# A change to a kernel

A Trainium2 kernel in Tile for eight cores. Each change is traced through the code before it is run; then its result is given, and at the end why.

## The inputs

From the reference program:

~~~python
D_MODEL = 1024
BATCH = 1
SEQ = 1024
DEPTH = 1
NSA_HEADS = 8
NSA_KV_GROUPS = 2
NSA_HEAD_DIM = 64
CMP_LEN = 32
CMP_STRIDE = 16
CMP_HIDDEN = 128
SLC_LEN = 64
N_SELECT = 16
WINDOW = 512
Q_BLOCK = 128
FORCE_SCORE = 1e4
HGRN_HEADS = 4
HGRN_KEY_DIM = 128
HGRN_VAL_DIM = 128
HGRN_CHUNK = 64
D_FF = -(-8 * D_MODEL // (3 * 256)) * 256
RMS_EPS = 1e-6
NSA_WIDTH = NSA_HEADS * NSA_HEAD_DIM
NSA_KV_WIDTH = NSA_KV_GROUPS * NSA_HEAD_DIM
HGRN_KEY_WIDTH = HGRN_HEADS * HGRN_KEY_DIM
HGRN_VAL_WIDTH = HGRN_HEADS * HGRN_VAL_DIM
MIX_WIDTH = NSA_WIDTH + HGRN_VAL_WIDTH
IN_SIZES = (NSA_WIDTH,) + (NSA_KV_WIDTH,) * 6 + (3 * NSA_HEADS, HGRN_KEY_WIDTH, HGRN_KEY_WIDTH, HGRN_VAL_WIDTH, HGRN_VAL_WIDTH)
IN_WIDTH = sum(IN_SIZES)
kernel_name = 'nsa_hgrn2_hybrid_layer'
_drawn_inputs = setup_float32
def setup_float32(seed: int = 0) -> dict:
    key = jax.random.key(0)
    k = jax.random.split(key, 17)
    f32 = jnp.float32
    dh = NSA_HEAD_DIM
    def nrm(kk, shape, scale):
        return jax.random.normal(kk, shape, f32) * scale
    return {
        'x': nrm(k[0], (BATCH, SEQ, D_MODEL), 1.0),
        'norm_mix': 1.0 + nrm(k[1], (DEPTH, D_MODEL), 0.02),
        'w_in': nrm(k[2], (DEPTH, D_MODEL, IN_WIDTH), D_MODEL ** -0.5),
        'q_norm': 1.0 + nrm(k[3], (DEPTH, dh), 0.02),
        'k_norm': 1.0 + nrm(k[4], (DEPTH, 3, dh), 0.02),
        'cmp_pos_k': nrm(k[5], (DEPTH, CMP_LEN, dh), 0.5),
        'cmp_pos_v': nrm(k[6], (DEPTH, CMP_LEN, dh), 0.5),
        'cmp_k_w1': nrm(k[7], (DEPTH, CMP_LEN * dh, CMP_HIDDEN), (CMP_LEN * dh) ** -0.5),
        'cmp_k_w2': nrm(k[8], (DEPTH, CMP_HIDDEN, dh), CMP_HIDDEN ** -0.5),
        'cmp_v_w1': nrm(k[9], (DEPTH, CMP_LEN * dh, CMP_HIDDEN), (CMP_LEN * dh) ** -0.5),
        'cmp_v_w2': nrm(k[10], (DEPTH, CMP_HIDDEN, dh), CMP_HIDDEN ** -0.5),
        'hgrn_lb_logits': nrm(k[11], (DEPTH + 1, HGRN_KEY_WIDTH), 0.5),
        'hgrn_o_norm': 1.0 + nrm(k[12], (DEPTH, HGRN_VAL_DIM), 0.02),
        'w_out': nrm(k[13], (DEPTH, MIX_WIDTH, D_MODEL), MIX_WIDTH ** -0.5),
        'norm_ffn': 1.0 + nrm(k[14], (DEPTH, D_MODEL), 0.02),
        'w_gate_up': nrm(k[15], (DEPTH, D_MODEL, 2 * D_FF), D_MODEL ** -0.5),
        'w_down': nrm(k[16], (DEPTH, D_FF, D_MODEL), D_FF ** -0.5),
    }
def setup_float32(seed=0):
    import zlib
    import numpy as np
    out = dict(_drawn_inputs(seed))
    spreads = {}
    factors = {'norm_mix': 4.07,
     'q_norm': 8.0,
     'k_norm': 8.0,
     'cmp_pos_k': 2.792,
     'hgrn_o_norm': 7.136,
     'norm_ffn': 13.1,
     'cmp_pos_v': 4.645}
    for name, (base, spread) in spreads.items():
        noise = np.random.default_rng([zlib.crc32(name.encode()), seed]).standard_normal(out[name].shape)
        drawn = base * np.exp(spread * noise) if base else spread * noise
        out[name] = jnp.asarray(drawn.astype(out[name].dtype))
    for name, factor in factors.items():
        out[name] = (out[name] * factor).astype(out[name].dtype)
    return out
def setup_inputs():
    return {k: jnp.asarray(v).astype(jnp.bfloat16) for k, v in setup_float32(0).items()}
~~~

## The kernel

This version passes the check below.

~~~python
import concourse.bass as bass
from concourse import mybir
bf = mybir.dt.bfloat16
f16 = mybir.dt.float16
f32 = mybir.dt.float32
u8 = mybir.dt.uint8
u16 = mybir.dt.uint16
ACT = mybir.ActivationFunctionType
ALU = mybir.AluOpType
AX = mybir.AxisListType
GROUPS = [list(range(8))]
NEG = -1.0e30
EPS = 1e-6
FMIN = 4.5e-5
def input_shard_spec():
    return {
        "x": (None, ("core_a", "core_b", "hbm"), None),
        "hgrn_lb_logits": (None, ("core_a", "core_b")),
        "hgrn_o_norm": (None, "hbm"),
    }
def after(tc, late, early, sync=True):
    cls = mybir.DependencyClass.Sync if sync else mybir.DependencyClass.NoSync
    tc.add_manual_dep(late.ins, early.ins.name, mybir.DependencyInfo(cls, mybir.DependencyReason.DATA), reason="order")
def kernel(tc, ins, outs):
    nc = tc.nc
    V, S, G, T, SP = nc.vector, nc.scalar, nc.gpsimd, nc.tensor, nc.sync
    x = ins["x"][0]
    w_in = ins["w_in"][0].rearrange("(k p) n -> p k n", p=128)
    out = outs[0][0]
    wg_cm = tc.sbuf_pool(name="wgu", bufs=1)
    wpool = wg_cm.__enter__()
    pw_cm = tc.sbuf_pool(name="pwo", bufs=1, side="right")
    pw = pw_cm.__enter__()
    pc_cm = tc.sbuf_pool(name="pc", bufs=1)
    pc = pc_cm.__enter__()
    p0_cm = tc.sbuf_pool(name="p0", bufs=1)
    p0 = p0_cm.__enter__()
    p1_cm = tc.sbuf_pool(name="p1", bufs=1)
    p1 = p1_cm.__enter__()
    psA_cm = tc.psum_pool(name="psA", bufs=2)
    psA = psA_cm.__enter__()
    psW_cm = tc.psum_pool(name="psW", bufs=2)
    psW = psW_cm.__enter__()
    psB_cm = tc.psum_pool(name="psB", bufs=2)
    psB = psB_cm.__enter__()
    def pA(shape, dt=f32):
        return psA.tile(shape, dt, name="pa", tag="pa")
    def pB(shape, dt=f32):
        return psB.tile(shape, dt, name="pb", tag="pb")
    def pW(shape, dt=f32):
        return psW.tile(shape, dt, name="pw", tag="pw")
    wgu = wpool.tile([128, 7, 5632], bf, name="wgu")
    wo = pw.tile([128, 8, 1024], bf, name="wo")
    xs = pc.tile([128, 1024], bf, name="xs")
    SP.dma_start(out=xs[:], in_=x[:, :])
    prm = p1.tile([8, 128], bf, name="prm", offset=3072)
    S.dma_start(out=prm[:], in_=ins["norm_mix"][0].rearrange("(k p) -> k p", p=128))
    prm2 = p1.tile([37, 128], bf, name="prm2", offset=3328)
    V.memset(prm2[:], 1.0)
    wkvp = p1.tile([128, 8, 768], bf, name="wkvp", offset=8192)
    for q in range(2):
        SP.dma_start(out=wkvp[:, 4 * q:4 * q + 4, :], in_=w_in[:, 4 * q:4 * q + 4, 512:1280])
    pid = SP.partition_id()
    g4 = pid // 4
    h2 = pid // 2
    def colseg(dst, off, n):
        return SP.dma_start(out=dst, in_=w_in[:, :, bass.ds(off, n)])
    w5 = p1.tile([128, 8, 128], bf, name="w5", offset=0)
    w1t = p1.tile([128, 8, 64], bf, name="w1t", offset=2048)
    w4 = p1.tile([128, 8, 128], bf, name="w4", offset=6144)
    wkv = p1.tile([128, 32, 128], bf, name="wkv", offset=8192)
    wt = p1.tile([128, 8, 132], bf, name="wt", offset=42048)
    kvcT = p1.tile([128, 8, 128], f16, name="kvcT", offset=18432)
    colseg(w1t[:], pid * 64, 64)
    G.dma_start(out=prm2[0:32, 64:128], in_=ins["cmp_pos_k"][0])
    G.dma_start(out=prm2[0:32, 0:64], in_=ins["cmp_pos_v"][0])
    G.dma_start(out=prm2[32:34, :], in_=ins["hgrn_lb_logits"][:, :])
    G.dma_start(out=prm2[34:35, 0:64], in_=ins["q_norm"][:, :])
    G.dma_start(out=prm2[35:36, :].rearrange("o (a d) -> o a d", a=2), in_=ins["k_norm"][:, 1:3, :])
    G.dma_start(out=prm2[36:37, 0:64], in_=ins["k_norm"][0][0:1, :])
    on_b = p0.tile([128, 64], bf, name="on_b")
    nfb = pc.tile([128, 8], bf, name="nfb")
    wk2 = p0.tile([128, 64], bf, name="wk2")
    wv2 = p0.tile([128, 64], bf, name="wv2")
    def mid_loads(gate):
        for d in (
            colseg(w5[:], h2 * 128 + 1816, 128),
            colseg(w4[:], h2 * 128 + 1304, 128),
        ):
            after(tc, d, gate)
    def late_loads(gate):
        ds = [
            SP.dma_start(out=wkv[64:128], in_=ins["cmp_k_w1"][0].rearrange("(l p) h -> p l h", p=64)),
            SP.dma_start(out=wkv[0:64], in_=ins["cmp_v_w1"][0].rearrange("(l p) h -> p l h", p=64)),
            SP.dma_start(out=wk2[:], in_=ins["cmp_k_w2"][0]),
            SP.dma_start(out=wv2[:], in_=ins["cmp_v_w2"][0]),
            colseg(wt[:, :, 0:64], pid * 64 + 2328, 64),
            colseg(wt[:, :, 64:128], pid * 64 + 2840, 64),
            colseg(wt[:, :, 128:131], pid * 3 + 1280, 3),
            SP.dma_start(out=on_b[:], in_=ins["hgrn_o_norm"][:, :].partition_broadcast(128)),
            SP.dma_start(out=nfb[:], in_=ins["norm_ffn"][0].rearrange("(k p) -> p k", p=128)),
        ]
        wov = ins["w_out"][0]
        wgv = ins["w_gate_up"][0].rearrange("(k p) n -> p k n", p=128)
        for k in range(7):
            ds.append(SP.dma_start(out=wgu[:, k, :], in_=wgv[:, k, :]))
            if k == 5:
                ds.append(SP.dma_start(out=wo[:], in_=wov.rearrange("(k p) n -> p k n", p=128)))
        for q, d in enumerate(ds):
            after(tc, d, gate)
            if q:
                after(tc, d, ds[q - 1], False)
    idb = pc.tile([128, 128], bf, name="idb")
    G.memset(idb[:], 1.0)
    G.affine_select(out=idb[:], in_=idb[:], compare_op=ALU.is_equal, fill=0.0, base=0, pattern=[[-1, 128]], channel_multiplier=1)
    idh = p0.tile([128, 128], f16, name="idh")
    G.tensor_copy(idh[:], idb[:])
    epsc = pc.tile([128, 1], f32, name="epsc")
    V.memset(epsc[:], EPS)
    zt = p0.tile([128, 128], bf, name="zt")
    V.memset(zt[:], 0.0)
    S.preload_act_table_set("natural_log_exp_and_others")
    scr = p0.tile([128, 1024], bf, name="E", tag="E", bufs=5)
    ss = p0.tile([128, 1], f32, name="ss")
    S.activation(scr[:], xs[:], ACT.Square, accum_out=ss[:])
    rx1 = p0.tile([128, 1], f32, name="rx1")
    S.activation(ss[:], ss[:], ACT.Ln, scale=1.0 / 1024, bias=epsc[:])
    rstd = S.activation(rx1[:], ss[:], ACT.Exp, scale=-0.5)
    xh = p0.tile([128, 1024], f16, name="E", tag="E", bufs=5)
    V.tensor_scalar_mul(xh[:], xs[:], rx1[:])
    ptp = pB([128, 8], bf)
    T.transpose(ptp[:], prm[:], idb[0:8, 0:8])
    nmT = pc.tile([128, 8], f32, name="nmT")
    V.tensor_copy(nmT[:], ptp[:])
    xl_ = []
    xT = []
    for a in range(2):
        ptx = pB([128, 4, 128], f16)
        for k in range(4):
            T.transpose(ptx[:, k, :], xh[:, (4 * a + k) * 128:(4 * a + k + 1) * 128], idh[:])
        xl = p0.tile([128, 4, 128], f16, name="E", tag="E", bufs=5)
        V.tensor_tensor(xl[:], ptx[:], nmT[:, 4 * a:4 * a + 4].unsqueeze(2).to_broadcast([128, 4, 128]), ALU.mult)
        xl_.append(xl)
        xT.append(p1.tile([128, 8, 4, 128], f16, name=f"xT{a}", offset=21568 + 8192 * a))
    with tc.collective(replica_groups=GROUPS, shared_outs=[xT[0][:], xT[1][:]], sems=2) as cc:
        incs = []
        for a in range(2):
            incs.append(cc.remote_dma_broadcast_einops(xT[a][:].rearrange("p r k t -> p r (k t)"), xl_[a][:].rearrange("p k t -> p (k t)"), remote_sem=cc.sems[a], repeat="R p f -> S p R f"))
        for a in range(2):
            cc.wait_inc(cc.sems[a], incs[a], acquire=[xT[a][:]])
    mC = p0.tile([128, 128], bf, name="mC")
    V.memset(mC[:], 0.0)
    G.affine_select(out=mC[:], in_=mC[:], compare_op=ALU.is_ge, fill=NEG, base=0, pattern=[[-1, 128]], channel_multiplier=1)
    mE = p0.tile([128, 128], bf, name="mE")
    V.memset(mE[:], 0.0)
    G.affine_select(out=mE[:], in_=mE[:], compare_op=ALU.is_gt, fill=NEG, base=0, pattern=[[1, 128]], channel_multiplier=-1)
    mM = p0.tile([128, 8, 63], bf, name="mM")
    V.memset(mM[:], 0.0)
    G.affine_select(out=mM[:], in_=mM[:], compare_op=ALU.is_ge, fill=NEG, base=-31, pattern=[[128, 8], [-16, 63]], channel_multiplier=1)
    bd = p0.tile([128, 128], bf, name="bd")
    V.memset(bd[:], 0.0)
    V.memset(bd[0:64, 0:64], 1.0)
    V.memset(bd[64:128, 64:128], 1.0)
    mDf = p0.tile([128, 128], f32, name="E", tag="E", bufs=5)
    V.memset(mDf[:], 1.0)
    G.affine_select(out=mDf[:], in_=mDf[:], compare_op=ALU.is_ge, fill=0.0, base=0, pattern=[[1, 128]], channel_multiplier=-1)
    G.affine_select(out=mDf[:], in_=mDf[:], compare_op=ALU.is_ge, fill=0.0, base=0, pattern=[[-16, 8], [0, 16]], channel_multiplier=1)
    mD = p0.tile([128, 128], u8, name="mD")
    G.tensor_copy(mD[:], mDf[:])
    onec = p0.tile([128, 1], f32, name="onec")
    V.memset(onec[:], 1.0)
    qa = p0.tile([128, 1024], f16, name="qa")
    ksa = p0.tile([128, 1024], f16, name="ksa")
    kwa = p0.tile([128, 1024], f16, name="kwa")
    kca = p0.tile([128, 64], f16, name="kca")
    V.memset(qa[64:128, :], 0.0)
    for t, r, n in ((ksa, 0, 1024), (kwa, 1, 1024), (kca, 2, 64)):
        V.memset(t[64:128, :], 1.0)
        G.affine_select(out=t[64:128, :], in_=t[64:128, :], compare_op=ALU.is_equal, fill=0.0, base=-r, pattern=[[0, n]], channel_multiplier=1)
    VV = p0.tile([128, 8, 3, 65], bf, name="VV")
    V.memset(VV[:, :, :, 64:65], 1.0)
    vca = p0.tile([64, 65], bf, name="vca")
    V.memset(vca[:, 64:65], 1.0)
    pkv = pA([128, 1024])
    for k in range(8):
        for lo, hi in ((0, 512), (512, 768)):
            kvm = T.matmul(pkv[:, lo:hi], lhsT=xl_[k // 4][:, k % 4, :], rhs=wkvp[:, k, lo:hi], start=(k == 0), stop=(k == 7))
        if k == 4:
            kvmm = kvm
    kv = pkv[:, 0:768].rearrange("p (b g d) -> p b g d", b=6, g=2)
    ksw = kv[:, 2:6:2]
    sk = p0.tile([128, 2, 2, 64], f32, name="z", tag="z", bufs=3)
    S.activation(sk[:], ksw, ACT.Square)
    rk4 = p0.tile([128, 2, 2], f32, name="rk4")
    V.tensor_reduce(rk4[:], sk[:], axis=AX.X, op=ALU.add)
    S.activation(rk4[:], rk4[:], ACT.Ln, scale=1.0 / 64, bias=epsc[:])
    rstd = S.activation(rk4[:], rk4[:], ACT.Exp, scale=-0.5)
    kn = p1.tile([128, 2, 256], f16, name="kn", offset=20480)
    V.tensor_tensor(kn[:, :, 0:128].rearrange("p g (b d) -> p b g d", b=2), ksw, rk4[:].unsqueeze(3).to_broadcast([128, 2, 2, 64]), ALU.mult)
    S.activation(kn[:, :, 128:192], kv[:, 1], ACT.Copy)
    S.activation(kn[:, :, 192:256], kv[:, 0], ACT.Copy)
    ptp = pB([128, 37], bf)
    T.transpose(ptp[:], prm2[:], idb[0:37, 0:37])
    prT = p0.tile([128, 37], f32, name="prT")
    V.tensor_copy(prT[:], ptp[:])
    pos = p0.tile([128, 32], bf, name="pos")
    V.tensor_copy(pos[:], ptp[:, 0:32])
    V.tensor_scalar_mul(prT[0:64, 34:35], prT[0:64, 34:35], 0.125)
    gn1 = prT[0:64, 34:35]
    gn2 = prT[:, 35:36]
    gn0 = prT[0:64, 36:37]
    pk1 = p0.tile([128, 2, 4, 256], f16, name="z", tag="z", bufs=3)
    pk2 = p0.tile([128, 2, 4, 128], f16, name="E", tag="E", bufs=5)
    V.tensor_copy(pk1[:, :, 0, 128:192].bitcast(bf), kv[:, 3])
    V.tensor_copy(pk1[:, :, 0, 192:256].bitcast(bf), kv[:, 5])
    ptk = pB([128, 4, 128], f16)
    for g in range(2):
        for e in range(2):
            tr = T.transpose(ptk[:, g * 2 + e, :], kn[:, g, e * 128:(e + 1) * 128], idh[:])
    V.tensor_scalar_mul(pk1[:, :, 0, 0:128], ptk[:, 0:4:2, :], gn2)
    S.activation(pk2[:, :, 0, :], ptk[:, 1:4:2, :], ACT.Copy)
    for g in range(2):
        V.tensor_copy(pk1[:, g, 1:4, :], pk1[:, g, 0:1, :].to_broadcast([128, 3, 256]))
        V.tensor_copy(pk2[:, g, 1:4, :], pk2[:, g, 0:1, :].to_broadcast([128, 3, 128]))
    rk1 = p1.tile([128, 8, 256], f16, name="rk1", offset=37952)
    with tc.collective(replica_groups=GROUPS, shared_outs=[rk1[:], kvcT[:]], sems=2) as cc:
        i1 = cc.remote_dma_broadcast_einops(rk1[:].bitcast(u16), pk1[:].rearrange("p g q f -> p (g q) f").bitcast(u16), remote_sem=cc.sems[0], rearrange="R p S f -> S p R f")
        i2 = cc.remote_dma_broadcast_einops(kvcT[:], pk2[:].rearrange("p g q f -> p (g q) f"), remote_sem=cc.sems[1], rearrange="R p S f -> S p R f")
        cc.wait_inc(cc.sems[0], i1, acquire=[rk1[:]])
        cc.wait_inc(cc.sems[1], i2, acquire=[kvcT[:]])
    G.tensor_copy(ksa[0:64, :].rearrange("p (r t) -> p r t", r=8), rk1[0:64, :, 0:128])
    G.tensor_copy(kwa[0:64, :].rearrange("p (r t) -> p r t", r=8), rk1[64:128, :, 0:128])
    vcopy = G.tensor_copy(VV[:, :, 0:2, 0:64], rk1[:, :, 128:256].bitcast(bf).rearrange("p r (b d) -> p r b d", b=2))
    def xr(k, hh):
        return xT[k // 4][:, hh * 4:hh * 4 + 4, k % 4, :]
    gate = []
    def proj_d(w, m):
        ps = pA([128, 1024])
        for k in range(8):
            for hh in range(2):
                mm = T.matmul(ps[:m, hh * 512:(hh + 1) * 512], lhsT=w[:, k, :m], rhs=xr(k, hh), start=(k == 0), stop=(k == 7))
                gate.append(mm)
        return ps
    def proj_h(w):
        ps = pA([128, 1024])
        for hh in range(2):
            for k in range(8):
                T.matmul(ps[:, hh * 512:(hh + 1) * 512], lhsT=w[:, k, :], rhs=xr(k, hh), start=(k == 0), stop=(k == 7))
        return ps
    qexp = []
    def qknorm(ps, m, gain):
        sqt = p0.tile([128, 1024], bf, name="E", tag="E", bufs=5)
        S.activation(sqt[:m], ps[:m], ACT.Square)
        tg = p0.tile([128, 1024], f16, name="tg", tag="tg", bufs=1)
        V.tensor_scalar_mul(tg[:m], ps[:m], gain)
        lnt = p0.tile([128, 1024], f32, name="z", tag="z", bufs=3)
        for hh in range(2):
            hs = slice(hh * 512, (hh + 1) * 512)
            pn = pB([128, 512])
            T.matmul(pn[:m], lhsT=bd[:m, :m], rhs=sqt[:m, hs], start=True, stop=True)
            S.activation(lnt[:m, hs], pn[:m], ACT.Ln, scale=1.0 / 64, bias=epsc[:m])
        rt = p0.tile([128, 1024], f16, name="E", tag="E", bufs=5)
        qexp.append(S.activation(rt[:m], lnt[:m], ACT.Exp, scale=-0.5))
        return tg, rt
    mid_loads(kvmm)
    ps = proj_d(w1t, 64)
    late_loads(gate[8])
    t1, r1 = qknorm(ps, 64, gn1)
    V.tensor_tensor(qa[0:64, :], t1[0:64, :], r1[0:64, :], ALU.mult)
    def compress():
        ph = pB([128, 2])
        for u in range(2):
            p = 64 - 64 * u
            for l in range(32):
                T.matmul(ph[:, u:u + 1], lhsT=wkv[p:p + 64, l, :], rhs=pos[p:p + 64, l:l + 1], start=(l == 0), stop=(l == 31))
        hb = p0.tile([128, 2], f32, name="hb")
        V.tensor_copy(hb[:], ph[:])
        ph = pB([128, 2, 64])
        for u in range(2):
            p = 64 - 64 * u
            for l in range(32):
                T.matmul(ph[:, u, 0:63], lhsT=wkv[p:p + 64, l, :], rhs=kvcT[p:p + 64].rearrange("p r t -> p (r t)")[:, l:l + 993:16], start=(l == 0), stop=(l == 31))
        hx = p0.tile([128, 2, 63], f32, name="hx")
        V.tensor_tensor(hx[:], ph[:, :, 0:63], hb[:].unsqueeze(2).to_broadcast([128, 2, 63]), ALU.add)
        h2t = p0.tile([128, 2, 63], f32, name="h2t")
        V.tensor_tensor(h2t[:], hx[:], hx[:], ALU.mult)
        V.tensor_scalar(h2t[:], h2t[:], 0.044715, 1.0, op0=ALU.mult, op1=ALU.add)
        V.tensor_tensor(h2t[:], h2t[:], hx[:], ALU.mult)
        V.tensor_scalar_max(h2t[:], h2t[:], -26.0)
        S.activation(h2t[:], h2t[:], ACT.Exp, scale=-1.5957691216057308)
        S.activation(h2t[:], h2t[:], ACT.Ln, bias=1.0)
        S.activation(h2t[:], h2t[:], ACT.Exp, scale=-1.0)
        gl = p0.tile([128, 2, 63], f16, name="gl")
        V.tensor_tensor(gl[:], hx[:], h2t[:], ALU.mult)
        pk = pB([128, 2, 64])
        T.matmul(pk[:64, 0, 0:63], lhsT=wk2[:], rhs=gl[:, 0, :], start=True, stop=True)
        T.matmul(pk[:63, 1, :], lhsT=gl[:, 1, :], rhs=wv2[:], start=True, stop=True)
        ksq = p0.tile([64, 63], bf, name="ksq")
        S.activation(ksq[:], pk[:64, 0, 0:63], ACT.Square)
        kg = p0.tile([64, 63], f32, name="kg")
        V.tensor_scalar_mul(kg[:], pk[:64, 0, 0:63], gn0)
        V.tensor_copy(vca[0:63, 0:64], pk[:63, 1, :])
        pn = pB([128, 64])
        T.matmul(pn[:64, 0:63], lhsT=bd[0:64, 0:64], rhs=ksq[:], start=True, stop=True)
        kl = p0.tile([64, 63], f32, name="kl")
        S.activation(kl[:], pn[:64, 0:63], ACT.Ln, scale=1.0 / 64, bias=epsc[:64])
        S.activation(kl[:], kl[:], ACT.Exp, scale=-0.5)
        V.tensor_tensor(kca[0:64, 0:63], kg[:], kl[:], ALU.mult)
    lb = p0.tile([128, 1], f32, name="lb")
    V.tensor_tensor(lb[:], prT[:, 33:34], prT[:, 32:33], ALU.subtract)
    V.tensor_scalar_min(lb[:], lb[:], 42.0)
    S.activation(lb[:], lb[:], ACT.Exp)
    V.tensor_scalar_add(lb[:], lb[:], 1.0)
    V.reciprocal(lb[:], lb[:])
    V.tensor_scalar_max(lb[:], lb[:], FMIN)
    oml = p0.tile([128, 1], f32, name="oml")
    V.tensor_scalar(oml[:], lb[:], -1.0, 1.0, op0=ALU.mult, op1=ALU.add)
    nom = p0.tile([128, 1], f32, name="nom")
    V.tensor_scalar_mul(nom[:], oml[:], -1.0)
    fg = p0.tile([128, 1024], f32, name="fg")
    l1 = p0.tile([128, 1024], f32, name="z", tag="z", bufs=3)
    bx = p0.tile([128, 1025], f32, name="bx")
    G.memset(bx[:, 0:1], 0.0)
    b = bx[:, 1:1025]
    kk = p0.tile([128, 1024], bf, name="kk")
    ps = proj_h(w5)
    for hh in range(2):
        hs = slice(hh * 512, (hh + 1) * 512)
        V.tensor_scalar_max(fg[:, hs], ps[:, hs], -42.0)
        S.activation(fg[:, hs], fg[:, hs], ACT.Exp, scale=-1.0)
        S.activation(l1[:, hs], fg[:, hs], ACT.Ln, bias=1.0)
        S.activation(fg[:, hs], fg[:, hs], ACT.Ln, scale=lb[:], bias=1.0)
        scan = V.tensor_tensor_scan(out=bx[:, 1 + hh * 512:513 + hh * 512], data0=fg[:, hs], data1=l1[:, hs], initial=bx[:, hh * 512:hh * 512 + 1], op0=ALU.add, op1=ALU.subtract)
    hq = p1.tile([128, 1024], f32, name="hq", offset=0)
    sq = p0.tile([128, 1024], bf, name="E", tag="E", bufs=5)
    qq = p0.tile([128, 1024], bf, name="qq")
    ps = proj_h(w4)
    for hh in range(2):
        hs = slice(hh * 512, (hh + 1) * 512)
        V.tensor_scalar_max(hq[:, hs], ps[:, hs], -42.0)
        S.activation(hq[:, hs], hq[:, hs], ACT.Exp, scale=-1.0)
    S.activation(hq[:], hq[:], ACT.Ln, bias=1.0)
    S.activation(sq[:], hq[:], ACT.Exp, scale=-1.0)
    V.tensor_tensor(qq[:], ps[:], sq[:], ALU.mult)
    S.activation(l1[:], l1[:], ACT.Exp, scale=-1.0)
    V.tensor_scalar(kk[:], l1[:], nom[:], oml[:], op0=ALU.mult, op1=ALU.add)
    compress()
    maxm = p0.tile([128, 8, 3], f32, name="maxm")
    negm = p0.tile([128, 8, 3], f16, name="negm")
    def half_max(ps, n, o):
        V.tensor_reduce(o, ps[:, 0:n], axis=AX.X, op=ALU.max)
    rmm = []
    def row_max(g):
        for i in range(4 * g, 4 * g + 4):
            q = qa[:, i * 128:(i + 1) * 128]
            ps = pA([128, 1024]) if g else pW([128, 512])
            nk = (i + 1) * 128
            for lo in range(0, nk, 512):
                hi = min(nk, lo + 512)
                T.matmul(ps[:, lo:hi], lhsT=q, rhs=ksa[:, lo:hi], start=True, stop=(hi != nk))
            mm = T.matmul(ps[:, nk - 128:nk], lhsT=idb[:], rhs=mC[:], start=False, stop=True)
            rmm.append(mm)
            half_max(ps, nk, maxm[:, i, 0:1])
            ps = pA([128, 1024]) if g else pW([128, 512])
            k0 = max(0, i - 4) * 128
            nw = nk - k0
            for lo in range(0, nw, 512):
                hi = min(nw, lo + 512)
                T.matmul(ps[:, lo:hi], lhsT=q, rhs=kwa[:, k0 + lo:k0 + hi], start=True, stop=False)
                if lo == 0 and i >= 4:
                    T.matmul(ps[:, 0:128], lhsT=idb[:], rhs=mE[:], start=False, stop=(hi != nw))
                if hi == nw:
                    T.matmul(ps[:, nw - 128:nw], lhsT=idb[:], rhs=mC[:], start=False, stop=True)
            half_max(ps, nw, maxm[:, i, 1:2])
    def finish_max(g):
        i = 4 * g
        pcm = pB([128, 4, 63])
        for ii in range(4):
            T.matmul(pcm[:, ii, :], lhsT=qa[:, (i + ii) * 128:(i + ii + 1) * 128], rhs=kca[:, 0:63], start=True, stop=False)
            T.matmul(pcm[:, ii, :], lhsT=idb[:], rhs=mM[:, i + ii, :], start=False, stop=True)
        ncm = p0.tile([128, 4], f32, name="ncm", tag="ncm", bufs=2)
        V.tensor_reduce(ncm[:], pcm[:], axis=AX.X, op=ALU.max)
        V.tensor_scalar_max(maxm[:, 4 * g:4 * g + 4, 2], ncm[:], -60000.0)
        V.tensor_scalar_mul(negm[:, 4 * g:4 * g + 4, :], maxm[:, 4 * g:4 * g + 4, :], -1.0)
        pm = pB([128, 512])
        for i in range(4):
            T.matmul(pm[64:67, i * 128:(i + 1) * 128], lhsT=negm[:, 4 * g + i, :], rhs=idh[:], start=True, stop=True)
        V.tensor_copy(qa[64:67, g * 512:(g + 1) * 512], pm[64:67, :])
    row_max(0)
    finish_max(0)
    sg = p0.tile([128, 8, 67], f32, name="sg")
    hg = p0.tile([128, 8, 67], f32, name="hg")
    sgg = p0.tile([128, 8, 64], bf, name="sgg")
    for c0 in range(0, 8, 3):
        n = min(3, 8 - c0)
        pt = pW([128, 3, 131])
        for i in range(n):
            for k in range(8):
                T.matmul(pt[:, i, :], lhsT=xT[k // 4][:, c0 + i, k % 4, :], rhs=wt[:, k, 0:131], start=(k == 0), stop=(k == 7))
        S.activation(VV[:, c0:c0 + n, 2, 0:64], pt[:, 0:n, 0:64], ACT.Copy)
        S.activation(hg[:, c0:c0 + n, :], pt[:, 0:n, 64:131], ACT.Copy)
    G.tensor_scalar_max(hg[:], hg[:], -42.0)
    S.activation(sg[:], hg[:], ACT.Exp, scale=-1.0)
    S.activation(sg[:], sg[:], ACT.Ln, bias=1.0)
    S.activation(sg[:], sg[:], ACT.Exp, scale=-1.0)
    G.tensor_tensor(sgg[:], hg[:, :, 0:64], sg[:, :, 0:64], ALU.mult)
    G.tensor_tensor(sgg[:], sgg[:], on_b[:].unsqueeze(1).to_broadcast([128, 8, 64]), ALU.mult)
    row_max(1)
    finish_max(1)
    mixN = pc.tile([128, 8, 64], bf, name="mixN")
    mixH = pc.tile([128, 8, 66], bf, name="mixH")
    PTc = p0.tile([128, 1024], bf, name="tg", tag="tg", bufs=1)
    pt_off = [37952, 38976, 40000, 41024, 20480] + [21568 + 1024 * q for q in range(12)]
    off = {}
    def scores(g):
        po = pv_zero(g)
        if g == 0:
            bins = [[("s", 0)], [("s", 1), ("s", 3)], [("s", 2), ("w", 2)], [("w", 0)], [("w", 1), ("w", 3)]]
        else:
            bins = [[("s", 0)], [("s", 1)], [("s", 2)], [("s", 3)], [("s", 4)], [("s", 5), ("s", 7)], [("s", 6), ("w", 1)],
                    [("w", 0), ("w", 2)], [("w", 3)], [("w", 4)], [("w", 5), ("w", 7)], [("w", 6)]]
        def seg(br, j):
            lo = max(4 * g, j)
            hi = 4 * g + 4
            if br == "w":
                hi = min(hi, j + 5)
            return lo, hi
        for bi, bn in enumerate(bins):
            ps = pW([128, 512])
            PT = p1.tile([128, 512], bf, name=f"PT{g}_{bi}", offset=pt_off[g * 5 + bi])
            pos = 0
            for br, j in bn:
                lo, hi = seg(br, j)
                n = (hi - lo) * 128
                ka = ksa if br == "s" else kwa
                dg = j >= 4 * g
                ed = br == "w" and hi == j + 5
                T.matmul(ps[:, pos:pos + n], lhsT=ka[:, j * 128:(j + 1) * 128], rhs=qa[:, lo * 128:hi * 128], start=True, stop=not (dg or ed))
                if dg:
                    T.matmul(ps[:, pos:pos + 128], lhsT=mC[:], rhs=idb[:], start=False, stop=not ed)
                if ed:
                    T.matmul(ps[:, pos + n - 128:pos + n], lhsT=mE[:], rhs=idb[:], start=False, stop=True)
                for i in range(lo, hi):
                    off[(br, j, i)] = PT[:, pos + (i - lo) * 128:pos + (i - lo) * 128 + 128]
                pos += n
            S.activation(PT[:, 0:pos], ps[:, 0:pos], ACT.Exp)
            for br, j in bn:
                lo, hi = seg(br, j)
                for i in range(lo, hi):
                    T.matmul(acc(po, g, i, 1 if br == "s" else 2), lhsT=off[(br, j, i)], rhs=VV[:, j, 0 if br == "s" else 1, :], start=False, stop=True, skip_group_check=True)
        pcc = pB([128, 512])
        T.matmul(pcc[:63, :], lhsT=kca[:, 0:63], rhs=qa[:, g * 512:(g + 1) * 512], start=True, stop=False)
        for i in range(4):
            T.matmul(pcc[:63, i * 128:(i + 1) * 128], lhsT=mM[:, 4 * g + i, :], rhs=idb[:], start=False, stop=(i == 3))
        S.activation(PTc[0:63, g * 512:(g + 1) * 512], pcc[:63, :], ACT.Exp)
        for i in range(4 * g, 4 * g + 4):
            T.matmul(acc(po, g, i, 0), lhsT=PTc[0:63, i * 128:(i + 1) * 128], rhs=vca[0:63, :], start=False, stop=True, skip_group_check=True)
        pv_out(g, po)
    def pv_zero(g):
        po = pA([128, 1024])
        for h in range(2):
            T.matmul(po[:, h * 512:h * 512 + 512], lhsT=zt[:], rhs=zt[:].unsqueeze(1).to_broadcast([128, 4, 128]), start=True, stop=False, skip_group_check=True)
        return po
    def acc(po, g, i, br):
        o = (i - 4 * g) // 2 * 512 + (i % 2) * 195 + br * 65
        return po[:, o:o + 65]
    def pv_out(g, po):
        v = po[:].rearrange("p (h x) -> p h x", h=2)[:, :, 0:390].rearrange("p h (i b e) -> p h i b e", i=2, b=3)
        cf = p0.tile([128, 2, 2, 3], f32, name="cf", tag="cf", bufs=2)
        om = p0.tile([128, 2, 2, 3, 64], f32, name="om", tag="om", bufs=1)
        V.tensor_scalar_max(cf[:].unsqueeze(4), v[:, :, :, :, 64:65], 1e-30)
        V.reciprocal(cf[:], cf[:])
        V.tensor_tensor(cf[:], cf[:], sg[:, 4 * g:4 * g + 4, 64:67].rearrange("p (h i) b -> p h i b", h=2), ALU.mult)
        for h in range(2):
            V.tensor_tensor(om[:, h], v[:, h, :, :, 0:64], cf[:, h].unsqueeze(3).to_broadcast([128, 2, 3, 64]), ALU.mult)
            with nc.allow_low_precision(reason="sum of three branches, rounded once for the exchange"):
                V.tensor_reduce(mixN[:, 4 * g + 2 * h:4 * g + 2 * h + 2, :], om[:, h].rearrange("p i b e -> p i e b"), axis=AX.X, op=ALU.add)
    scores(0)
    qh = p1.tile([128, 1024], bf, name="qh", offset=0)
    kh = p1.tile([128, 1024], bf, name="kh", offset=2048)
    ke = p1.tile([128, 1024], bf, name="ke", offset=4096)
    qc = p1.tile([128, 1024], bf, name="qc", offset=6144)
    zi = [0]
    def zsub(view_b, ref, shape_pat, **kw):
        z = p0.tile([128, 1024], f32, name="z", tag="z", bufs=3)
        eng = G
        zi[0] += 1
        zv = z[:].rearrange(shape_pat, **kw)
        after(tc, eng.tensor_tensor(zv, view_b, ref, ALU.subtract), vcopy, False)
        return z
    def bc(ap, shape):
        return ap.to_broadcast(shape)
    b16 = b.rearrange("p (n c) -> p n c", c=16)
    z = zsub(b16, bc(b16[:, :, 7:8], [128, 64, 16]), "p (n c) -> p n c", c=16)
    e = p0.tile([128, 1024], bf, name="E", tag="E", bufs=5)
    S.activation(e[:], z[:], ACT.Exp)
    V.tensor_tensor(qh[:], qq[:], e[:], ALU.mult)
    e = p0.tile([128, 1024], bf, name="E", tag="E", bufs=5)
    S.activation(e[:], z[:], ACT.Exp, scale=-1.0)
    V.tensor_tensor(kh[:], kk[:], e[:], ALU.mult)
    b128 = b.rearrange("p (n c) -> p n c", c=128)
    z = zsub(b128, bc(b128[:, :, 127:128], [128, 8, 128]), "p (n c) -> p n c", c=128)
    e = p0.tile([128, 1024], bf, name="E", tag="E", bufs=5)
    S.activation(e[:], z[:], ACT.Exp, scale=-1.0)
    V.tensor_tensor(ke[:], kk[:], e[:], ALU.mult)
    pk = pB([128, 8, 128], bf)
    for c in range(8):
        T.transpose(pk[:, c, :], ke[:, c * 128:(c + 1) * 128], idb[:])
    ket = p1.tile([128, 8, 128], bf, name="ket", offset=8192)
    V.tensor_copy(ket[:], pk[:])
    s128 = bx[:, 0:1024].rearrange("p (n c) -> p n c", c=128)
    z = zsub(b128, bc(s128[:, :, 0:1], [128, 8, 128]), "p (n c) -> p n c", c=128)
    e = p0.tile([128, 1024], bf, name="E", tag="E", bufs=5)
    S.activation(e[:], z[:], ACT.Exp)
    V.tensor_tensor(qc[:], qq[:], e[:], ALU.mult)
    gd = p0.tile([128, 8], f32, name="gd")
    S.activation(gd[:].unsqueeze(2), z[:].rearrange("p (n c) -> p n c", c=128)[:, :, 127:128], ACT.Exp)
    pr = pB([128, 8, 64])
    for c in range(7):
        T.matmul(pr[:, c, :], lhsT=ket[:, c, :], rhs=VV[:, c, 2, 0:64], start=True, stop=True)
    st = p0.tile([128, 8, 64], f32, name="st")
    sb = p0.tile([128, 8, 64], bf, name="sb")
    V.tensor_copy(st[:, 1, :], pr[:, 0, :])
    G.tensor_copy(sb[:, 1, :], st[:, 1, :])
    for c in range(1, 7):
        V.scalar_tensor_tensor(st[:, c + 1, :], st[:, c, :], gd[:, c:c + 1], pr[:, c, :], op0=ALU.mult, op1=ALU.add)
        G.tensor_copy(sb[:, c + 1, :], st[:, c + 1, :])
    X = {}
    for B in (64, 32, 16):
        n = 512 // B
        bv = b.rearrange("p (n c) -> p n c", c=2 * B)
        z = zsub(bv, bc(bv[:, :, B - 1:B], [128, n, 2 * B]), "p (n c) -> p n c", c=2 * B)
        e = p0.tile([128, 1024], bf, name="E", tag="E", bufs=5)
        hv = lambda t: t[:].rearrange("p (n h c) -> p h n c", h=2, c=B)
        S.activation(hv(e)[:, 1], hv(z)[:, 1], ACT.Exp)
        S.activation(hv(e)[:, 0], hv(z)[:, 0], ACT.Exp, scale=-1.0)
        xl = p1.tile([128, 1024], bf, name=f"xl{B}", offset={64: 10240, 32: 12288, 16: 14336}[B])
        V.tensor_tensor(hv(xl)[:, 1], hv(e)[:, 1], hv(qq)[:, 1], ALU.mult)
        xlast = V.tensor_tensor(hv(xl)[:, 0], hv(e)[:, 0], hv(kk)[:, 0], ALU.mult)
        X[B] = xl
    scores(1)
    rxN = pc.tile([128, 8, 64], bf, name="rxN")
    with tc.collective(replica_groups=GROUPS, shared_outs=[rxN[:]], sems=1) as cc:
        inc = cc.remote_dma_broadcast_einops(rxN[:], mixN[:], remote_sem=cc.sems[0], rearrange="R p S f -> S p R f")
        cc.wait_inc(cc.sems[0], inc, acquire=[rxN[:]])
    at = p0.tile([128, 8, 128], bf, name="E", tag="E", bufs=5)
    for hh in range(2):
        pl = pB([128, 4, 128])
        z0 = T.matmul(pl[:], lhsT=zt[:], rhs=zt[:].unsqueeze(1).to_broadcast([128, 4, 128]), start=True, stop=False, skip_group_check=True)
        after(tc, z0, xlast)
        for c in range(4 * hh, 4 * hh + 4):
            for B in (64, 32, 16):
                for s0 in range(0, 128, 2 * B):
                    T.matmul(pl[s0:s0 + B, c % 4, s0 + B:s0 + 2 * B], lhsT=X[B][:, c * 128 + s0:c * 128 + s0 + B],
                             rhs=X[B][:, c * 128 + s0 + B:c * 128 + s0 + 2 * B], start=False, stop=True, skip_group_check=True)
        ah = at[:, 4 * hh:4 * hh + 4, :]
        S.activation(ah, pl[:], ACT.Copy)
        pd = pB([128, 4, 128])
        for c in range(4 * hh, 4 * hh + 4):
            T.matmul(pd[:, c % 4, :], lhsT=kh[:, c * 128:(c + 1) * 128], rhs=qh[:, c * 128:(c + 1) * 128], start=True, stop=True)
        V.copy_predicated(ah, mD[:].unsqueeze(1).to_broadcast([128, 4, 128]), pd[:])
    po = pB([128, 8, 64])
    for c in range(8):
        T.matmul(po[:, c, :], lhsT=at[:, c, :], rhs=VV[:, c, 2, 0:64], start=True, stop=(c == 0))
        if c:
            T.matmul(po[:, c, :], lhsT=qc[:, c * 128:(c + 1) * 128], rhs=sb[:, c, :], start=False, stop=True)
    V.tensor_tensor(mixH[:, :, 0:64], po[:], sgg[:], ALU.mult)
    osq = p0.tile([128, 8, 64], f32, name="z", tag="z", bufs=3)
    S.activation(osq[:], po[:], ACT.Square)
    V.tensor_reduce(mixH[:, :, 64:66].bitcast(f32), osq[:], axis=AX.X, op=ALU.add)
    rxH = pc.tile([128, 8, 66], bf, name="rxH")
    with tc.collective(replica_groups=GROUPS, shared_outs=[rxH[:]], sems=1) as cc:
        inc = cc.remote_dma_broadcast_einops(rxH[:].bitcast(u16), mixH[:].bitcast(u16), remote_sem=cc.sems[0], rearrange="R p S f -> S p R f")
        cc.wait_inc(cc.sems[0], inc, acquire=[rxH[:]])
    px2 = pA([128, 1024])
    def out_proj(src, k0):
        pt = pB([128, 4, 128], bf)
        for j in range(4):
            T.transpose(pt[:, j, :], src[:, j * 128:(j + 1) * 128], idb[:])
        mT = pc.tile([128, 4, 128], bf, name="mT", tag="mT", bufs=2)
        V.tensor_copy(mT[:], pt[:])
        for hh in range(2):
            for j in range(4):
                T.matmul(px2[:, hh * 512:(hh + 1) * 512], lhsT=mT[:, j, :], rhs=wo[:, k0 + j, hh * 512:(hh + 1) * 512], start=(k0 + j == 0), stop=(k0 + j == 7))
    out_proj(rxN[:].rearrange("p r f -> p (r f)"), 0)
    s4 = pc.tile([128, 4], f32, name="s4")
    sv = rxH[:, :, 64:66].bitcast(f32).rearrange("p (h e) o -> p h (e o)", e=2)
    V.tensor_tensor(s4[:].unsqueeze(2), sv[:, :, 0:1], sv[:, :, 1:2], ALU.add)
    S.activation(s4[:], s4[:], ACT.Ln, scale=1.0 / 128, bias=epsc[:])
    r4 = pc.tile([128, 4], f32, name="r4")
    S.activation(r4[:], s4[:], ACT.Exp, scale=-0.5)
    mn = pc.tile([128, 8, 64], bf, name="mn")
    mnop = V.tensor_tensor(mn[:].rearrange("p (h e) f -> p h e f", e=2), rxH[:, :, 0:64].rearrange("p (h e) f -> p h e f", e=2),
                           r4[:].unsqueeze(2).unsqueeze(3).to_broadcast([128, 4, 2, 64]), ALU.mult)
    out_proj(mn[:].rearrange("p r f -> p (r f)"), 4)
    p1_cm.__exit__(None, None, None)
    p0_cm.__exit__(None, None, None)
    p3_cm = tc.sbuf_pool(name="p3", bufs=1, reuse_waits="tile")
    p3 = p3_cm.__enter__()
    wg7 = p3.tile([128, 5632], bf, name="wg7")
    after(tc, SP.dma_start(out=wg7[:], in_=ins["w_gate_up"][0][896:1024, :]), mnop)
    x2b = p3.tile([128, 1024], bf, name="x2b")
    x2 = p3.tile([128, 1024], f32, name="x2")
    hT = p3.tile([128, 8, 128], bf, name="hT")
    sc2 = p3.tile([128, 1024], bf, name="sc2")
    ss2 = p3.tile([128, 2], f32, name="ss2")
    for hh in range(2):
        hs = slice(hh * 512, (hh + 1) * 512)
        V.tensor_tensor(x2b[:, hs], px2[:, hs], xs[:, hs], ALU.add)
        pt = pB([128, 4, 128], bf)
        for k in range(4):
            T.transpose(pt[:, k, :], x2b[:, hh * 512 + k * 128:hh * 512 + (k + 1) * 128], idb[:])
        V.tensor_tensor(hT[:, 4 * hh:4 * hh + 4, :], pt[:], nfb[:, 4 * hh:4 * hh + 4].unsqueeze(2).to_broadcast([128, 4, 128]), ALU.mult)
    for hh in range(2):
        hs = slice(hh * 512, (hh + 1) * 512)
        V.tensor_tensor(x2[:, hs], px2[:, hs], xs[:, hs], ALU.add)
        S.activation(sc2[:, hs], x2[:, hs], ACT.Square, accum_out=ss2[:, hh:hh + 1])
    sst = p3.tile([128, 1], f32, name="sst")
    V.tensor_tensor(sst[:], ss2[:, 0:1], ss2[:, 1:2], ALU.add)
    rs2 = p3.tile([128, 1], f32, name="rs2")
    S.activation(rs2[:], sst[:], ACT.Ln, scale=1.0 / 1024, bias=epsc[:])
    ex = S.activation(rs2[:], rs2[:], ACT.Exp, scale=-0.5)
    pre = S.preload_act_table(ACT.Silu)
    if pre is not None:
        after(tc, pre, ex, False)
    wd = p3.tile([128, 22, 1024], bf, name="wd")
    wdv = ins["w_down"][0].rearrange("(k p) n -> p k n", p=128)
    for q in range(0, 22, 4):
        after(tc, SP.dma_start(out=wd[:, q:min(22, q + 4), :], in_=wdv[:, q:min(22, q + 4), :]), mnop)
    aT = p3.tile([128, 22, 128], bf, name="aT")
    for c in range(6):
        n = 512 if c < 5 else 256
        ps = pA([128, 2, 512])
        for u in range(2):
            for k in range(8):
                T.matmul(ps[:, u, 0:n], lhsT=hT[:, k, :], rhs=(wgu[:, k, :] if k < 7 else wg7[:])[:, u * 2816 + c * 512:u * 2816 + c * 512 + n], start=(k == 0), stop=(k == 7))
        sl = p3.tile([128, 512], bf, name="sl", tag="sl", bufs=2)
        S.activation(sl[:, 0:n], ps[:, 0, 0:n], ACT.Silu, scale=rs2[:])
        ac = p3.tile([128, 512], bf, name="ac", tag="ac", bufs=2)
        V.scalar_tensor_tensor(ac[:, 0:n], ps[:, 1, 0:n], rs2[:], sl[:, 0:n], op0=ALU.mult, op1=ALU.mult)
        pt = pB([128, 4, 128], bf)
        for q in range(n // 128):
            T.transpose(pt[:, q, :], ac[:, q * 128:(q + 1) * 128], idb[:])
        V.tensor_copy(aT[:, c * 4:c * 4 + n // 128, :], pt[:, 0:n // 128, :])
    for q, (c0, w) in enumerate(((0, 256), (256, 256), (512, 256), (768, 256))):
        qs = slice(c0, c0 + w)
        pdn = pB([128, w])
        for k in range(22):
            T.matmul(pdn[:], lhsT=aT[:, k, :], rhs=wd[:, k, qs], start=(k == 0), stop=(k == 21))
        ob = p3.tile([128, w], bf, name=f"ob{q}")
        V.tensor_tensor(ob[:], pdn[:], x2[:, qs], ALU.add)
        ev = p3.tile([128, 8, w], bf, name=f"ev{q}")
        with tc.collective(replica_groups=GROUPS, shared_outs=[ev[:]], sems=1) as cc:
            inc = cc.remote_dma_broadcast_einops(ev[:], ob[:], remote_sem=cc.sems[0], repeat="R p f -> S p R f")
            cc.wait_inc(cc.sems[0], inc, acquire=[ev[:]])
        SP.dma_start(out=out[:, qs].rearrange("(r p) f -> p r f", p=128), in_=ev[:])
    p3_cm.__exit__(None, None, None)
    pw_cm.__exit__(None, None, None)
    psB_cm.__exit__(None, None, None)
    psW_cm.__exit__(None, None, None)
    psA_cm.__exit__(None, None, None)
    pc_cm.__exit__(None, None, None)
    wg_cm.__exit__(None, None, None)
~~~

## The check

Each version is built for the chip and then run in the instruction-level simulator with its race detector on. The run must end, and the outputs must be finite and agree with the reference within bounds. A version can fail by a data race, a semaphore race, a deadlock, NaN or inf, wrong values, a read of memory that it has not written, or a refusal by the build. The simulator fills memory that was never written with NaN and refuses most reads of bytes that still belong to an earlier tile. Tile gives a tile its slot at its first write; tiles of one tag take their slots in the order in which the code first writes them, while other ready work may be reordered; a deadlock over slots is found when the kernel is built. The race detector takes semaphore waits and drains, with what follows from them, as order. Queue order serves between TensorE's matmuls and transposes, except in the row-tile case below; on another engine it does not order a compute instruction's write after an earlier compute instruction's read, whatever the distance. It also counts as data races, when nothing orders them, two engines on one PSUM bank and 32-partition quadrant, reads included; two matmuls from different row tiles of one tiling mode into one bank and quadrant; and two Pool instructions in which different Q7 cores both read or both write the same 16 partitions, the cores being counted from each operand's start partition. A wait on an engine's compute instruction covers its earlier compute instructions. Most reads of SBUF or PSUM bytes last written under another tensor's name are refused, padding included.

## Change 1, to the kernel above

~~~diff
--- before.py
+++ after.py
@@ -266,7 +266,7 @@
     ps = proj_d(w1t, 64)
     late_loads(gate[8])
     t1, r1 = qknorm(ps, 64, gn1)
-    V.tensor_tensor(qa[0:64, :], t1[0:64, :], r1[0:64, :], ALU.mult)
+    qam = V.tensor_tensor(qa[0:64, :], t1[0:64, :], r1[0:64, :], ALU.mult)
     def compress():
         ph = pB([128, 2])
         for u in range(2):
@@ -279,7 +279,7 @@
         for u in range(2):
             p = 64 - 64 * u
             for l in range(32):
-                T.matmul(ph[:, u, 0:63], lhsT=wkv[p:p + 64, l, :], rhs=kvcT[p:p + 64].rearrange("p r t -> p (r t)")[:, l:l + 993:16], start=(l == 0), stop=(l == 31))
+                cm = T.matmul(ph[:, u, 0:63], lhsT=wkv[p:p + 64, l, :], rhs=kvcT[p:p + 64].rearrange("p r t -> p (r t)")[:, l:l + 993:16], start=(l == 0), stop=(l == 31))
         hx = p0.tile([128, 2, 63], f32, name="hx")
         V.tensor_tensor(hx[:], ph[:, :, 0:63], hb[:].unsqueeze(2).to_broadcast([128, 2, 63]), ALU.add)
         h2t = p0.tile([128, 2, 63], f32, name="h2t")
@@ -306,6 +306,7 @@
         S.activation(kl[:], pn[:64, 0:63], ACT.Ln, scale=1.0 / 64, bias=epsc[:64])
         S.activation(kl[:], kl[:], ACT.Exp, scale=-0.5)
         V.tensor_tensor(kca[0:64, 0:63], kg[:], kl[:], ALU.mult)
+        return cm
     lb = p0.tile([128, 1], f32, name="lb")
     V.tensor_tensor(lb[:], prT[:, 33:34], prT[:, 32:33], ALU.subtract)
     V.tensor_scalar_min(lb[:], lb[:], 42.0)
@@ -324,27 +325,31 @@
     b = bx[:, 1:1025]
     kk = p0.tile([128, 1024], bf, name="kk")
     ps = proj_h(w5)
+    scans = []
     for hh in range(2):
         hs = slice(hh * 512, (hh + 1) * 512)
-        V.tensor_scalar_max(fg[:, hs], ps[:, hs], -42.0)
+        fc = V.tensor_scalar_max(fg[:, hs], ps[:, hs], -42.0)
+        if hh == 0:
+            after(tc, qam, fc, False)
         S.activation(fg[:, hs], fg[:, hs], ACT.Exp, scale=-1.0)
         S.activation(l1[:, hs], fg[:, hs], ACT.Ln, bias=1.0)
         S.activation(fg[:, hs], fg[:, hs], ACT.Ln, scale=lb[:], bias=1.0)
-        scan = V.tensor_tensor_scan(out=bx[:, 1 + hh * 512:513 + hh * 512], data0=fg[:, hs], data1=l1[:, hs], initial=bx[:, hh * 512:hh * 512 + 1], op0=ALU.add, op1=ALU.subtract)
+        scans.append(V.tensor_tensor_scan(out=bx[:, 1 + hh * 512:513 + hh * 512], data0=fg[:, hs], data1=l1[:, hs], initial=bx[:, hh * 512:hh * 512 + 1], op0=ALU.add, op1=ALU.subtract))
     hq = p1.tile([128, 1024], f32, name="hq", offset=0)
     sq = p0.tile([128, 1024], bf, name="E", tag="E", bufs=5)
     qq = p0.tile([128, 1024], bf, name="qq")
     ps = proj_h(w4)
     for hh in range(2):
         hs = slice(hh * 512, (hh + 1) * 512)
-        V.tensor_scalar_max(hq[:, hs], ps[:, hs], -42.0)
+        hc = V.tensor_scalar_max(hq[:, hs], ps[:, hs], -42.0)
+        after(tc, hc, scans[hh], False)
         S.activation(hq[:, hs], hq[:, hs], ACT.Exp, scale=-1.0)
     S.activation(hq[:], hq[:], ACT.Ln, bias=1.0)
     S.activation(sq[:], hq[:], ACT.Exp, scale=-1.0)
     V.tensor_tensor(qq[:], ps[:], sq[:], ALU.mult)
     S.activation(l1[:], l1[:], ACT.Exp, scale=-1.0)
     V.tensor_scalar(kk[:], l1[:], nom[:], oml[:], op0=ALU.mult, op1=ALU.add)
-    compress()
+    cmm = compress()
     maxm = p0.tile([128, 8, 3], f32, name="maxm")
     negm = p0.tile([128, 8, 3], f16, name="negm")
     def half_max(ps, n, o):
@@ -357,9 +362,10 @@
             nk = (i + 1) * 128
             for lo in range(0, nk, 512):
                 hi = min(nk, lo + 512)
-                T.matmul(ps[:, lo:hi], lhsT=q, rhs=ksa[:, lo:hi], start=True, stop=(hi != nk))
-            mm = T.matmul(ps[:, nk - 128:nk], lhsT=idb[:], rhs=mC[:], start=False, stop=True)
-            rmm.append(mm)
+                mm = T.matmul(ps[:, lo:hi], lhsT=q, rhs=ksa[:, lo:hi], start=True, stop=(hi != nk))
+                if lo == 0:
+                    rmm.append(mm)
+            T.matmul(ps[:, nk - 128:nk], lhsT=idb[:], rhs=mC[:], start=False, stop=True)
             half_max(ps, nk, maxm[:, i, 0:1])
             ps = pA([128, 1024]) if g else pW([128, 512])
             k0 = max(0, i - 4) * 128
@@ -387,16 +393,19 @@
             T.matmul(pm[64:67, i * 128:(i + 1) * 128], lhsT=negm[:, 4 * g + i, :], rhs=idh[:], start=True, stop=True)
         V.tensor_copy(qa[64:67, g * 512:(g + 1) * 512], pm[64:67, :])
     row_max(0)
+    after(tc, rmm[0], cmm, False)
     finish_max(0)
     sg = p0.tile([128, 8, 67], f32, name="sg")
     hg = p0.tile([128, 8, 67], f32, name="hg")
     sgg = p0.tile([128, 8, 64], bf, name="sgg")
+    wtm = []
     for c0 in range(0, 8, 3):
         n = min(3, 8 - c0)
         pt = pW([128, 3, 131])
         for i in range(n):
             for k in range(8):
-                T.matmul(pt[:, i, :], lhsT=xT[k // 4][:, c0 + i, k % 4, :], rhs=wt[:, k, 0:131], start=(k == 0), stop=(k == 7))
+                mm = T.matmul(pt[:, i, :], lhsT=xT[k // 4][:, c0 + i, k % 4, :], rhs=wt[:, k, 0:131], start=(k == 0), stop=(k == 7))
+        wtm.append(mm)
         S.activation(VV[:, c0:c0 + n, 2, 0:64], pt[:, 0:n, 0:64], ACT.Copy)
         S.activation(hg[:, c0:c0 + n, :], pt[:, 0:n, 64:131], ACT.Copy)
     G.tensor_scalar_max(hg[:], hg[:], -42.0)
@@ -406,6 +415,8 @@
     G.tensor_tensor(sgg[:], hg[:, :, 0:64], sg[:, :, 0:64], ALU.mult)
     G.tensor_tensor(sgg[:], sgg[:], on_b[:].unsqueeze(1).to_broadcast([128, 8, 64]), ALU.mult)
     row_max(1)
+    for i in range(3):
+        after(tc, rmm[4 + i], wtm[i], False)
     finish_max(1)
     mixN = pc.tile([128, 8, 64], bf, name="mixN")
     mixH = pc.tile([128, 8, 66], bf, name="mixH")
~~~

### Trace

1. The diff, in order.
   - (a) `qam` names the V multiply that writes `qa[0:64, :]`.
   - (b) `cm` names each second-loop matmul of `compress`, and `return cm` hands back the last.
   - (c) `scans = []`; `fc` names the clamp into `fg` (PSUM tag `pa`, f32), and for hh=0 `after(tc, qam, fc, False)` is added. The scans go into the list.
   - (d) `hc` names the clamp into `hq`, with `after(tc, hc, scans[hh], False)`.
   - (e) `cmm = compress()`.
   - (f) `rmm` now holds the lo==0 matmul of each row instead of the mask matmul.
   - (g) `after(tc, rmm[0], cmm, False)`.
   - (h) `wtm` collects the last projection matmul of each `pt`, and `after(tc, rmm[4 + i], wtm[i], False)` runs for i=0..2.
   - No operand, shape, tile, offset, flag or semaphore is edited.

2. Names and indices. `row_max(0)` runs i=0..3. For each, `for lo in range(0, nk, 512)` starts at lo=0, so it appends once: rmm[0..3]. `row_max(1)` runs i=4..7 with nk=640, 768, 896, 1024. Its lo values are 0 and 512, and only lo=0 appends, giving rmm[4..7]. `range(0, 8, 3)` gives c0=0, 3, 6, so `wtm` has 3 entries. The edges use rmm[4], [5], [6] against wtm[0], [1], [2], all in range, and the lists are filled before the `after` calls. No other line reads `rmm`, so the change of member breaks no other use. `mm` in `row_max` is local; the outer `mm` is set in the `wt` loop before `wtm.append(mm)`. `cm` is set 64 times, the last at u=1, l=31.

3. Engine of each NoSync edge. `after(..., False)` gives only schedule order. `qam` and `fc` are both V; `hc` and the scans are both V; rmm, `cmm` and wtm are all T. No data passes along any of these edges: `qam` reads `t1` and `r1` but not `fg`; `hc` reads PSUM but not `bx`; rmm[0] reads `qa` and `ksa` but not `ph`. No synchronisation was replaced by an unsynchronised edge, and the semaphores that Tile derives from accesses remain.

4. Does `qam` after `fc` close a cycle, given that `qam` is written earlier in the code? The predecessors of `fc` are the matmuls of `proj_h(w5)`. These need `w5` (gated by `kvmm`), `xT`, and the third `pa` tile. `pa` has two slots: `pkv` takes one, the `w1t` projection the other, and w5's tile takes the slot freed by `pkv`. The readers of `pkv` are the Square, the `kn` multiply, two Copies, and the two `pk1` copies; none reads `qa`. `xT` comes from `xl_`, which does not depend on `qa`. `fg` has a single first writer and no earlier holder. So no path leads from `qam` to `fc`, and the edge is acyclic.

5. Does holding `qam` back starve a slot? Until `qam` runs, `rt` keeps an `E` slot and `t1` keeps the only `tg` slot. The next `tg` tile is `PTc`, first written in `scores(0)`, which needs `qa` and therefore `qam` anyway. `E` has 5 slots, first written in order scr, xh, xl, xl, mDf, pk2, sqt, rt, sq. The tile `sq` can take the slot of a tile before `rt` (the second `xl`, read by the kv matmuls and the broadcast). `fc` itself uses no `E`, `tg` or `z` tile, so it cannot wait on what `qam` holds. `lnt` in `z` is read by the Exp and not by `qam`; `l1` is the fourth `z` tile and takes the slot that `sk` freed. This closes without a circular wait.

6. `hc` after `scans[hh]`. scans[0] needs `fg` half 0 and `l1` half 0, both from w5's tile; scans[1] also needs bx column 512 from scans[0]. `l1` needs the slot of `sk`, whose reader is the `rk4` reduction. The w4 tile takes the `pa` slot of the `w1t` projection, freed by Square and the `tg` multiply; it is not needed by either scan. `hq` at offset 0 covers 4096 bytes over `w5` (0–2048) and `w1t` (2048–3072); `hc` only starts later, after those weights were read. No path goes from `hc` to a scan.

7. rmm[0] after `cmm`. `cmm` needs `wkv`, `kvcT`, and the second `ph` in `pb`. Before `ph` the `pb` order is the transposes and the two `pn` tiles, all drained by S or V with no `pw` user. The `pb` tiles of `finish_max` come after compress in the code, so the order of first writes agrees. rmm[0] opens the first `pw` tile, and nothing in `compress` reads that tag. The `wkv` loads wait only on gate[8], a `w1t` matmul. No cycle.

8. rmm[4..6] after wtm[0..2]. `wtm` uses `pw`: `row_max(0)` writes eight such tiles, then three `pt` tiles follow. pt 0 and 1 need the last `half_max` reads on V; pt 2 needs the S Copies of pt 0. None touches the `pa` tiles of `row_max(1)`. rmm[4] opens a `pa` slot freed by w5's clamps or by w4's `qq` multiply, both earlier than `row_max(1)`. rmm[5] opens its slot after earlier reductions of row 4. wtm[1] and wtm[2] wait on no `pa` tile, so holding rmm[5] cannot hold them back. `pv_zero` remains after all of them in the order of the tag.

9. Can a new order expose a PSUM conflict or stale read? The reorderings keep program-order dependencies: `qa` readers still depend on `qam`, and its rows 64–66 still come from `finish_max` through tracked accesses. Bank sharing still goes tile by tile: the start matmul at lo=0 and the mask matmul keep their flags, and both stay on TensorE, whose matmuls, per the Trainium skill's PSUM page, start and complete in program order. No Pool instruction is added or moved.

10. Weighing. The riskiest item is the edge from `qam` to the later-written `fc`: it would deadlock if `fc` needed anything released by `qam`. The line `ps = proj_h(w5)`, drawing its `pa` slot from `pkv` rather than from anything `qam` frees, closes it. A small doubt stays about a backward-pointing edge in the builder, on which the Trainium skill does not say. The remaining edges point forward on one engine and carry no data. The forecast is that the version passes with unchanged values.

Verdict before the run: it passes the check (chance of passing: 90 in 100).

### Result

The version failed with a data race.

~~~text
concourse.bass_interp.WorkerRaceCondition: Worker process crashed during simulation: 1 (exit code 1), 2 (exit code 1), 3 (exit code 1), 4 (exit code 1), 5 (exit code 1), 6 (exit code 1), 7 (exit code 1)
Worker 1 raised bass_rust.PsumBankConflict: PSUM bank conflict (core 0): PE WRITE(pb_416) and the earlier PE WRITE(pb_416) both use PSUM bank 7, partitions 0-31, and nothing orders them: the earlier instruction is PE instruction #224 and engine PE is only synchronized with PE instructions through #106. PSUM collision: two Tensor Engine matmuls from different row tiles (stationary operands at SBUF partitions 64 and 0, tiling mode 64x128) write the same PSUM bank quadrant (partitions 0-127 and 0-127) without ordering. The PE array runs different row tiles of one tiling mode concurrently; on trn2 [cut]
Prior Instruction I-448 :  PE Matmult out=[dt.float32@pb_416_set:[[2, 128], [1, 1]]] in=[dt.bfloat16@pos_266_set+2079:[[32, 64], [1, 1]], dt.bfloat16@wkv_134_set+266112:[[4096, 64], [1, 128]]] start_tensor_calc=False stop_tensor_calc=True tile_size=(64, 128) tile_position=(64, 0) ldweights=False  layer=timed_kernel
Current Instruction I-449 :  PE Matmult out=[dt.float32@pb_416_set+1:[[2, 128], [1, 1]]] in=[dt.bfloat16@pos_266_set:[[32, 64], [1, 1]], dt.bfloat16@wkv_134_set:[[4096, 64], [1, 128]]] start_tensor_calc=True stop_tensor_calc=False tile_size=(64, 128) tile_position=(0, 0) ldweights=False  layer=timed_kernel
Prior Instruction Traceback:
File "kernel.py", line 352, in kernel
cmm = compress()
File "kernel.py", line 275, in compress
T.matmul(ph[:, u:u + 1], lhsT=wkv[p:p + 64, l, :], rhs=pos[p:p + 64, l:l + 1], start=(l == 0), stop=(l == 31))
~~~

## Trying a fix

In `compress`, I-448 ends the u=0 bias column (`wkv[64:128]`, row tile 64) and I-449 starts u=1 (row tile 0). Both write `pb_416` in bank 7, in 64x128 mode; the message is cut after that. PE is synchronized only through #106. The code up to I-448 holds 112 transposes and matmuls; two counts each give #224, so likely no `row_max` work lies before I-448. `after(tc, rmm[0], cmm, False)` forces this, and keeps such work from between the two groups too: it puts the first `pw` tile, hence all `row_max(0)` matmuls, behind `compress`. Earlier such work likely separated the groups. Queue order does not serve across row tiles, so a repair must part the banks. One `pb` tile per u does so and keeps every edge. The second loop, `ph[:, u, 0:63]`, has the same slip and gets the same cure.

~~~diff
--- before.py
+++ after.py
@@ -269,18 +269,18 @@
     qam = V.tensor_tensor(qa[0:64, :], t1[0:64, :], r1[0:64, :], ALU.mult)
     def compress():
-        ph = pB([128, 2])
+        hb = p0.tile([128, 2], f32, name="hb")
         for u in range(2):
+            ph = pB([128, 1])
             p = 64 - 64 * u
             for l in range(32):
-                T.matmul(ph[:, u:u + 1], lhsT=wkv[p:p + 64, l, :], rhs=pos[p:p + 64, l:l + 1], start=(l == 0), stop=(l == 31))
-        hb = p0.tile([128, 2], f32, name="hb")
-        V.tensor_copy(hb[:], ph[:])
-        ph = pB([128, 2, 64])
+                T.matmul(ph[:], lhsT=wkv[p:p + 64, l, :], rhs=pos[p:p + 64, l:l + 1], start=(l == 0), stop=(l == 31))
+            V.tensor_copy(hb[:, u:u + 1], ph[:])
+        hx = p0.tile([128, 2, 63], f32, name="hx")
         for u in range(2):
+            ph = pB([128, 64])
             p = 64 - 64 * u
             for l in range(32):
-                cm = T.matmul(ph[:, u, 0:63], lhsT=wkv[p:p + 64, l, :], rhs=kvcT[p:p + 64].rearrange("p r t -> p (r t)")[:, l:l + 993:16], start=(l == 0), stop=(l == 31))
-        hx = p0.tile([128, 2, 63], f32, name="hx")
-        V.tensor_tensor(hx[:], ph[:, :, 0:63], hb[:].unsqueeze(2).to_broadcast([128, 2, 63]), ALU.add)
+                cm = T.matmul(ph[:, 0:63], lhsT=wkv[p:p + 64, l, :], rhs=kvcT[p:p + 64].rearrange("p r t -> p (r t)")[:, l:l + 993:16], start=(l == 0), stop=(l == 31))
+            V.tensor_tensor(hx[:, u, :], ph[:, 0:63], hb[:, u:u + 1].to_broadcast([128, 63]), ALU.add)
         h2t = p0.tile([128, 2, 63], f32, name="h2t")
         V.tensor_tensor(h2t[:], hx[:], hx[:], ALU.mult)
~~~

The u=0 and u=1 tiles occupy the two `pb` slots in turn, so the row tiles write different banks, and a slot is rewritten only after its V reader. PSUM stays at eight banks and the sums keep their order. Two more tiles pass through `pb`, but each is freed by one V instruction that needs nothing later, so a deadlock looks unlikely. The remaining risk is a shifted schedule that exposes another unordered pair. Chance of passing: 86 in 100.

The patched version passed the check.

The run confirms that one `pb` tile per u, in both loops, removes the reported conflict and shows no second fault; the patched version was not run on a chip. It cures the fault and keeps every edge. The try's sentence that a repair "must part the banks" is too strict: a real wait that holds the u=1 matmuls until the u=0 group has completed would also order the pair. Each second-loop tile now reuses the slot of a bias tile and waits for its V copy, an overlap given up. The second-loop hunks were not tested alone, and what kept the groups apart before the change stays unproven.

## Why change 1 failed

The check's rule decides: queue order does not serve between different row tiles of one tiling mode in one bank and quadrant. Before the change only the schedule likely protected these lines: `wkv[0:64]` loads after `wkv[64:128]`, `row_max(0)` matmuls could fill the gap, and their `pW` slots wait on `half_max`. On a chip the hazard is real: the Trainium skill's PSUM page reports silently wrong sums at 1–2 fp32 columns per matmul and error 1004 from 4.

The trace in hindsight. Step 9 went wrong. It said matmuls "start and complete in program order" and let that settle bank sharing. The check says queue order serves "except in the row-tile case below", and the same PSUM page leaves that synchronisation to software. Only the `row_max` matmuls were examined there, never the pair in `compress`.

Step 7 named the new edge but asked only whether it closes a cycle. It did not ask which work the edge removes from between the u=0 and u=1 loops. `p = 64 - 64 * u`, one `ph` for both values of `u`, and no explicit wait between them showed, before the run, a pair that only the schedule could order. The exact passing schedule was not needed to see that risk.

Step 3 is right that the semaphores Tile derives remain, but Tile orders two successive TensorE accesses to one bank of one tile by queue order alone, so none of those semaphores is placed to separate this pair. Step 1 labels `fg` "PSUM tag `pa`"; `fg` is an SBUF tile in `p0`, and only the clamp's source `ps` is in PSUM. Step 7's statement that the `wkv` loads wait "only on gate[8]" is false: `wkv` at offset 8192 reuses bytes of `wkvp`, so the loads also follow the kv matmuls that read `wkvp`; this closes no cycle. Step 10 named the edge from `qam` to `fc` the riskiest and weighed only deadlock, so the race stayed out of its forecast.

To carry over. When a scheduling edge moves matmuls away from a stretch of TensorE code, look there for writes from different row tiles of one tiling mode into one PSUM bank and quadrant. Queue order does not protect them, and an order that came from interleaved work can vanish.
